# A change to a kernel

A Trainium2 kernel in raw Bass. Each change is traced through the code before it is run; then its result is given, and at the end why.

## The inputs

From the reference program:

~~~python
D_MODEL = 1024
BATCH = 1
SEQ = 1024
DEPTH = 2
N_MIXERS = 2
EXPAND = 2
D_INNER = EXPAND * D_MODEL
HEAD_SIZE = 64
N_HEADS = D_INNER // HEAD_SIZE
LORA_DECAY = 64
LORA_A = 64
LORA_V = 32
N_LERP = 6
CONV_WIDTH = 3
N_RWKV = (DEPTH + 1) // 2
N_CONV = DEPTH // 2
RMS_EPS = 1e-6
GN_EPS = 64e-5
L2_EPS = 1e-12
DEPTH_2 = 1
D_MIX = D_MODEL
ATT_HEADS = 8
ATT_HEAD_DIM = 64
ATT_WIDTH = ATT_HEADS * ATT_HEAD_DIM
KV_LATENT = 128
IDX_HEADS = 8
IDX_DIM = 32
TOPK_MAX = 256
Q_BLOCK = 128
SSM_WIDTH = D_MIX - ATT_WIDTH
GROUP_CH = 16
N_GROUPS = SSM_WIDTH // GROUP_CH
STATE = 64
DT_MIN = 0.001
DT_MAX = 0.1
LN_EPS = 1e-5
DEEPNORM_ALPHA = (2 * DEPTH_2) ** 0.25
DEEPNORM_BETA = (8 * DEPTH_2) ** -0.25
SPLITS = (ATT_WIDTH, KV_LATENT, IDX_HEADS * IDX_DIM, IDX_DIM, IDX_HEADS, ATT_WIDTH, SSM_WIDTH, SSM_WIDTH)
D_IN = sum(SPLITS)
_drawn_inputs = setup_inputs
def setup_inputs(seed=0):
    out = dict(first_inputs(seed))
    for name, value in second_inputs(seed + 1).items():
        if name != "x":
            out[name + "_2"] = value
    return out
def setup_inputs(seed=0):
    import zlib
    import numpy as np
    out = dict(_drawn_inputs(seed))
    spreads = {}
    factors = {'a_w1': 4.399,
     'a_w2': 4.371,
     'a_lnw': 4.951,
     'a_lnb': 4.961,
     'b_norm': 2.926,
     'final_norm': 2.872,
     'kv_norm_g_2': 8.0,
     'w_uk_2': 3.329,
     'w_uv_2': 2.762,
     'log_dt_2': 64.0,
     'a_re_2': 64.0,
     'a_im_2': 64.0,
     'b_re_2': 64.0,
     'b_im_2': 64.0,
     'c_re_2': 64.0,
     'c_im_2': 64.0,
     'b_glu_2': 64.0,
     'ln_b_2': 5.699}
    for name, (base, spread) in spreads.items():
        noise = np.random.default_rng([zlib.crc32(name.encode()), seed]).standard_normal(out[name].shape)
        drawn = base * np.exp(spread * noise) if base else spread * noise
        out[name] = __import__('jax').numpy.asarray(drawn.astype(out[name].dtype))
    for name, factor in factors.items():
        out[name] = (out[name] * factor).astype(out[name].dtype)
    return out
~~~

## The kernel

This version passes the check below. Parts that the changes do not touch are left out, as marked.

~~~python
import math
from contextlib import ExitStack
import concourse.bass as bass
from concourse import mybir
F32 = mybir.dt.float32
F32R = mybir.dt.float32r
ACT = mybir.ActivationFunctionType
ALU = mybir.AluOpType
P = 128
SEQ = 1024
D = 1024
DI = 2048
ND = D // P
NF = DI // P
HEAD = 64
HALF = 512
NHALF = SEQ // HALF
CH = 64
NCH = 4
PASS = NCH * CH
NPASS = HALF // PASS
CONV = 3
# ... lines 23 to 28 left out
    def __init__(self, nc, prefix):
        self.nc, self.prefix = nc, prefix
# ... lines 31 to 41 left out
    k.update((n, scratch[i]) for i, n in enumerate(("b16", "b32", "b64", "work")))
# ... lines 43 to 45 left out
        count = [0]
# ... lines 47 to 50 left out
        def select(t, compare, base, pattern, mult, fill, blocks=None):
# ... lines 52 to 69 left out
        step(nc.gpsimd.tensor_tensor(work[:, :], k["ident"][:, :], work[:, :], ALU.add))
        by_head("center", work)
        for name, base in (("upper_incl", 0), ("upper", -1)):
# ... lines 73 to 93 left out
        def sb(name, shape, dt=F32):
            return ctx.enter_context(nc.sbuf_tensor("a_" + name, shape, dt))
        s = Semaphores(nc, "a_")
        bank = [ctx.enter_context(nc.psum_tensor(f"a_bank{i}", [P, HALF], F32)) for i in range(8)]
# ... lines 98 to 131 left out
        sc = {n: sb("sc_" + n, [P, NCH, CH]) for n in ("Arb", "Aak", "Ark", "M32", "M64")}
# ... lines 133 to 147 left out
        junk = ends[:, 0:2, :].rearrange("p a b -> p (a b)")
        x_tok = d["x"][0].rearrange("(h b q) n -> h q b n", h=SEQ // PASS, q=P)
        w_in = d["a_w_in"][0].rearrange("j (k q) n -> j q k n", q=P)
# ... lines 151 to 153 left out
            def _(sp):
                for i, n in enumerate(VEC):
                    src = d[n][0] if n != "a_rk" else d[n][0].rearrange("h n -> (h n)")
                    sp.dma_start(rows1[i * NF:(i + 1) * NF, :], src.rearrange("(r c) -> r c", c=P)).then_inc(s["rows"], 16)
                sp.dma_start(rows2[0:ND, :], d["a_norm"][0].rearrange("(r c) -> r c", c=P)).then_inc(s["rows"], 16)
                sp.dma_start(rows2[ND:7 * ND, :], d["a_mu"][0].rearrange("j (r c) -> (j r) c", c=P)).then_inc(s["rows"], 16)
                sp.dma_start(lwa1[:, :, w_rows], d["a_w1"][0].rearrange("(k q) n -> q k n", q=P)).then_inc(s["lora1"], 16)
                sp.dma_start(lwa1[:, :, a_rows], d["a_a1"][0].rearrange("(k q) n -> q k n", q=P)).then_inc(s["lora1"], 16)
            @block.tensor
            def _(pe):
                pe.wait_ge(s["rows"], 16 * (len(VEC) + 2))
                pe.wait_ge(s["const"], 1)
                nv, nd = len(VEC) * NF, 7 * ND
                nc.tensor.transpose(bank[0][:, 0:nv], rows1[0:nv, :], k["ident"][0:nv, 0:nv]).then_inc(s["pg"], 1)
                nc.tensor.transpose(bank[1][:, 0:nd], rows2[0:nd, :], k["ident"][0:nd, 0:nd]).then_inc(s["cols"], 1)
# ... lines 169 to 195 left out
            def _(act):
                act.wait_ge(s["const"], 1)
                nc.scalar.activation(t["y"][:, 0:1], k["ident"][:, 0:1], ACT.Copy).then_inc(s["bonus_out"], 1)
# ... lines 199 to 241 left out
                mm, ident = nc.tensor.matmul, k["ident"]
# ... lines 243 to 274 left out
                def keys(m, lo, hi):
                    pe.wait_ge(s["lerps"], m // NF * ND + hi if m == 0 else (m // NF + 1) * ND)
                    r = project(bank[1][:, 0:PASS], 1, lerp[m // NF % 2]["k"], lo, hi)
                    if hi == ND:
                        r.then_inc(s["pk"], 1)
# ... lines 280 to 537 left out
                def keys(m, e):
                    act.wait_ge(s["pk"], m + 1)
                    a(t["ksq"][:, :], bank[1][:, 0:PASS], ACT.Square, scale=e["pc"][:, KK:KK + 1]).then_inc(s["ksq"], 1)
                    a(t["kk"][:, :], bank[1][:, 0:PASS], ACT.Copy, scale=e["pc"][:, KK:KK + 1]).then_inc(s["kr"], 1)
# ... lines 542 to 700 left out
                def keys(m, e):
                    v.wait_ge(s["kf"], m + 1)
                    v.wait_ge(s["kr"], m + 1)
                    tt(t["k2"][:, :], bank[1][:, 0:PASS], t["k2"][:, :], ALU.mult).then_inc(s["k2"], 1)
                    tt(t["as"][:, :], t["as"][:, :], t["kk"][:, :], ALU.mult).then_inc(s["ka"], 1)
                    v.wait_ge(s["eLN"], m + 1)
                    side_by_side(e, 0, t["kk"], t["eLp"])
                    v.wait_ge(s["ka"], m + 1)
                    tt(t["as"][:, :], t["as"][:, :], t["eN"][:, :], ALU.mult).then_inc(s["kan"], 1)
                    v.wait_ge(s["k2"], m + 1)
                    by_chunk(e["K"], t["k2"], t["eN"])
# ... lines 712 to 858 left out
        def sb(name, shape, dt=F32):
            return ctx.enter_context(nc.sbuf_tensor("m_" + name, shape, dt))
        s = Semaphores(nc, "m_")
        bank = [ctx.enter_context(nc.psum_tensor(f"m_bank{i}", [P, HALF], F32)) for i in range(4)]
        wide = [ctx.enter_context(nc.psum_tensor(f"m_wide{i}", [P, HALF], F32)) for i in range(NHALF)]
# ... lines 864 to 925 left out
                                r = nc.tensor.matmul(o[:, b * P:(b + 1) * P], resid[j % 2][:, h * (HALF // P) + b, :], base["ident"][:, :], start=False, stop=(b == HALF // P - 1))
# ... lines 927 to 987 left out
        def sb(name, shape, dt=F32):
            return ctx.enter_context(nc.sbuf_tensor("b_" + name, shape, dt))
        s = Semaphores(nc, "b_")
        bank = [ctx.enter_context(nc.psum_tensor(f"b_bank{i}", [P, HALF], F32)) for i in range(6)]
        wide = ctx.enter_context(nc.psum_tensor("b_wide", [P, SEQ], F32))
# ... lines 993 to 1000 left out
        acc, th, y = sb("acc", [P, HALF]), sb("th", [P, HALF]), sb("y", [P, HALF])
        ht = [sb(f"ht{i}", [P, HALF]) for i in range(2)]
        sq = [sb(f"sq{i}", [P, SEQ]) for i in range(2)]
        rows = sb("rows", [P, P])
        cols = sb("cols", [P, 2 * ND + CONV * NF])
# ... lines 1006 to 1009 left out
        w_in = d["b_w_in"][0].rearrange("(k q) n -> q k n", q=P)
# ... lines 1011 to 1059 left out
                nc.tensor.transpose(bank[0][:, 0:nrow], rows[0:nrow, :], base["ident"][0:nrow, 0:nrow]).then_inc(s["cols"], 1)
                for i in range(4):
                    nc.tensor.transpose(bank[4][:, 0:nrow], rows[0:nrow, :], base["ident"][0:nrow, 0:nrow]).then_inc(s[f"p{i}"], 1)
                nc.tensor.transpose(bank[4][:, 0:nrow], rows[0:nrow, :], base["ident"][0:nrow, 0:nrow]).then_inc(s["pout"], 2)
# ... lines 1064 to 1135 left out
            def _(pool):
                for h in range(NHALF):
                    with pool.Fori(0, NF) as f:
                        pool.wait_ge(s["yL"], f + (h * NF + 1))
                        pool.wait_ge(s["yR"], f + (h * NF + 1))
                        yR_f, yL_f = (t[:, bass.ds(f, 1), :].rearrange("p o n -> p (o n)") for t in (yR, yL))
                        low(nc.gpsimd, yL_f, y[:, :], yR_f).then_inc(s["yL"], 1)
# ... lines 1143 to 1231 left out
SUB = 8
# ... lines 1233 to 1235 left out
AH, AD = 8, 64
IH, IDIM = 8, 32
TOPK = 256
NB = SEQ // P
ALPHA = 2.0 ** 0.25
LN_EPS = 1e-5
OFF_Q, OFF_C, OFF_QI, OFF_KI, OFF_WI, OFF_GA, OFF_U, OFF_GS = 0, 512, 640, 896, 928, 936, 1448, 1960
SSM = 512
LEAST = -3.4028234663852886e38
MASKED = -1e30
# ... lines 1246 to 1249 left out
class Chain:
    def __init__(self, eng, sem):
        self.eng, self.sem, self.n = eng, sem, 0
    def __call__(self, ins):
# ... lines 1254 to 1260 stand in the diff
        with ExitStack() as ctx:
# ... lines 1262 to 1268 stand in the diff
            bb1, bb2 = sb("bb1", [P, GRP, GCH]), sb("bb2", [P, GRP, GCH])
# ... lines 1270 to 1275 left out
            def sp1(name, shape):
                return sub.enter_context(nc.sbuf_tensor("s_" + name, shape, F32))
            bank = [sub.enter_context(nc.psum_tensor(f"s_bank{i}", [P, HALF], F32)) for i in range(5)]
            wide = sub.enter_context(nc.psum_tensor("s_wide", [P, 2 * HALF], F32))
# ... lines 1280 to 1289 left out
            with nc.Block() as block:
                @block.sync
                def _(sp):
                    sp.dma_start(wu[:, :, :], w_in[:, :, OFF_U:OFF_U + SSM]).then_inc(s["wu"], 16)
                    for n, t in (("a_re_2", ar), ("a_im_2", ai)):
                        for h in range(2):
                            sp.dma_start(t[:, h * STATES:(h + 1) * STATES], d[n][0]).then_inc(s["ld"], 16)
                    sp.dma_start(dt[:, :], d["log_dt_2"][0].rearrange("(g o) -> g o", o=1)).then_inc(s["ld"], 16)
                    for n, t in (("b_re_2", b1[0:64]), ("b_im_2", b1[64:128]), ("b_im_2", b2[0:64]), ("b_re_2", b2[64:128])):
                        sp.dma_start(t, d[n][0].rearrange("g p c -> p g c")).then_inc(s["ldb"], 16)
                    for n, t in (("c_re_2", ca[:, :, 0:64]), ("c_im_2", ca[:, :, 64:128]), ("c_im_2", cb[:, :, 0:64]), ("c_re_2", cb[:, :, 64:128])):
                        sp.dma_start(t, d[n][0].rearrange("g c p -> (g c) p").rearrange("(b q) p -> q b p", q=P)).then_inc(s["ldc"], 16)
                    sp.dma_start(dr[:, :], d["d_skip_2"][0]).then_inc(s["ldd"], 16)
                @block.gpsimd
                def _(pool):
                    ch = Chain(pool, s["jm"])
                    ch(nc.gpsimd.memset(jm[:, :], 0.0))
                    ch(nc.gpsimd.affine_select(out=jm[:, :], in_=jm[:, :], compare_op=ALU.not_equal, fill=1.0, base=64, pattern=[[-1, P]], channel_multiplier=1))
                    ch(nc.gpsimd.affine_select(out=jm[:, :], in_=jm[:, :], compare_op=ALU.not_equal, fill=-1.0, base=-64, pattern=[[-1, P]], channel_multiplier=1))
                    nc.gpsimd.memset(t4[:, :, :], 0.0)
                    nc.gpsimd.memset(xb[:, :, :], 0.0).then_inc(s["zero"], 1)
# ... lines 1311 to 1322 left out
                            m = nc.tensor.transpose(bank[2 + i][:, b * P:(b + 1) * P], t[:, b, :], base["ident"][:, :])
                        m.then_inc(s["cT"], 1)
                    pe.wait_ge(s["ldd"], 16)
                    nc.tensor.transpose(bank[4][0:GCH, 0:GRP], dr[:, :], base["ident"][0:GRP, 0:GRP]).then_inc(s["dT"], 1)
                    pe.wait_ge(s["pw"], 1)
                    for i in range(NK):
                        m = nc.tensor.transpose(wide[:, i * GRP:(i + 1) * GRP], pw[:, i, :], base["ident"][0:GRP, 0:GRP])
# ... lines 1330 to 1343 left out
                def _(v):
# ... lines 1345 to 1400 left out
                    ch(tt(bb1[:, :, :], bb1[:, :, :], t3, ALU.add))
# ... lines 1402 to 1410 stand in the diff
            a4 = sb("a4", [P, NK, GB])
            u4 = sb("u4", [P, GB, SUB, GCH])
            bs = sb("bs", [P, GB, GCH])
            stb, cm, t9 = sb("stb", [P, GB, SUB, GCH]), sb("cm", [P, GB, SUB + 1, GCH]), sb("t9", [P, GB, SUB + 1, GCH])
            us, bm = sb("us", [P, GB, NSUB]), sb("bm", [P, GB, P])
            kl = t9[0:GCH, :, :, :].rearrange("p g k c -> p (g k c)")[:, 0:GB * P].rearrange("p (g c) -> p g c", c=P)
            proj = ctx.enter_context(nc.psum_tensor("s_proj", [P, SEQ], F32))
# ... lines 1418 to 1422 left out
            with nc.Block() as block:
                @block.sync
                def _(sp):
                    with sp.Fori(0, GRP // GB) as gb:
                        for i, o in enumerate(PROJ):
                            sp.wait_ge(s["proj"], gb * len(PROJ) + i + 1)
                            sp.dma_start(wp[i][:, :, :], w_in[:, :, bass.ds(gb * P + o, P)]).then_inc(s[f"wp{i}"], 16)
                        sp.wait_ge(s["kl"], gb + 1)
                        for i in range(SUB):
                            sp.dma_start(t4[i * GCH:(i + 1) * GCH, :, (SUB - 1 - i) * GCH:], kl[:, :, 0:(i + 1) * GCH]).then_inc(s["t4"], 16)
# ... lines 1433 to 1451 left out
                            m = nc.tensor.transpose(turned[:, g * P:(g + 1) * P], u4[:, g, :, :].rearrange("p i c -> p (i c)"), base["ident"][:, :])
# ... lines 1453 to 1455 left out
                            m = nc.tensor.transpose(turned_b[:, g * P:(g + 1) * P], stb[:, g, :, :].rearrange("p i c -> p (i c)"), base["ident"][:, :])
# ... lines 1457 to 1508 left out
                def _(v):
                    tt, ts, stt = nc.vector.tensor_tensor, nc.vector.tensor_scalar, nc.vector.scalar_tensor_tensor
                    with v.Fori(0, GRP // GB) as gb:
# ... lines 1512 to 1553 left out
                        ts(y2[:, :, bass.ds(gb * GB * GCH, GB * GCH)].rearrange("p i (g c) -> p g i c", c=GCH),
                           y_out[:, :].rearrange("p (g i c) -> p g i c", g=GB, c=GCH), 1.0, None, ALU.mult).then_inc(s["y2"], 1)
            s.give_back()
        with ExitStack() as ctx:
            def sb(name, shape, dt=F32):
                return ctx.enter_context(nc.sbuf_tensor("g_" + name, shape, dt))
            s = Semaphores(nc, "g_")
            bank = [ctx.enter_context(nc.psum_tensor(f"g_bank{i}", [P, SEQ], F32)) for i in range(4)]
            NE = SSM // P
            yT = sb("yT", [P, NE, SEQ])
            wg = sb("wg", [P, NE, 2 * SSM])
            ws = sb("ws", [P, ND, SSM])
            rows = sb("rows", [2 * NE, P])
            bias = sb("bias", [P, 2 * NE])
            hbias = sb("hbias", [P, 2 * NE])
# ... lines 1569 to 1580 stand in the diff
                        for n in steps:
                            k, hf = divmod(n, NHALF)
                            t = slice(hf * HALF, (hf + 1) * HALF)
                            m = nc.tensor.matmul(bank[2 + e % 2][:, t], ws[:, k, e * P:(e + 1) * P], xT[:, k, t], start=(k == 0), stop=(k == ND - 1))
                        if steps[-1] == ND * NHALF - 1:
# ... lines 1586 to 1592 stand in the diff
                        for e in range(NE):
                            m = nc.tensor.transpose(bank[j % 2][:, e * P:(e + 1) * P], y2[:, j, e * P:(e + 1) * P], base["ident"][:, :])
                        m.then_inc(s["yTp"], 1)
                        if j == 0:
                            pe.wait_ge(s["ws"], 16)
                        if j == SUB // 2:
                            pe.wait_ge(s["bias"], 1)
# ... lines 1600 to 1605 stand in the diff
                            if e:
# ... lines 1607 to 1612 left out
                        if e + 2 < NE:
                            pe.wait_ge(s["out2"], e + 1)
# ... lines 1615 to 1626 stand in the diff
                        if e:
                            act.wait_ge(s["out0"], e)
                        nc.scalar.activation(th[:, :], bank[1][:, :], ACT.Tanh, scale=0.5, bias=hbias[:, NE + e:NE + e + 1]).then_inc(s["out1"], 1)
# ... lines 1630 to 1632 left out
                        nc.scalar.activation(sg[:, :], bank[2 + e % 2][:, :], ACT.Tanh, scale=0.5).then_inc(s["tg"], 1)
                @block.vector
                def _(v):
                    tt, ts, stt = nc.vector.tensor_tensor, nc.vector.tensor_scalar, nc.vector.scalar_tensor_tensor
                    v.wait_ge(s["bT"], 1)
# ... lines 1638 to 1654 stand in the diff
                        v.wait_ge(s["p0"], e + 1)
                        stt(th[:, :], bank[0][:, :], bias[:, e:e + 1], th[:, :], ALU.add, ALU.mult).then_inc(s["val"], 1)
                        v.wait_ge(s["tg"], e + 1)
                        ch(ts(sg[:, :], sg[:, :], 0.5, 0.5, ALU.mult, ALU.add))
                        tt(sg[:, :], bank[2 + e % 2][:, :], sg[:, :], ALU.mult).then_inc(s["out2"], 1)
# ... lines 1660 to 1667 stand in the diff
        s = Semaphores(nc, "t_")
        big = [ctx.enter_context(nc.psum_tensor(f"t_big{i}", [P, SEQ], F32)) for i in range(2)]
# ... lines 1670 to 1678 stand in the diff
        wuv = sb("wuv", [P, AH, AD])
        with ExitStack() as sub:
            def sb2(name, shape, dt=F32):
                return sub.enter_context(nc.sbuf_tensor("tp_" + name, shape, dt))
# ... lines 1683 to 1688 left out
            with nc.Block() as block:
                @block.sync
                def _(sp):
# ... lines 1692 to 1705 stand in the diff
                    m.then_inc(s["pwuk"], 1)
                    pe.wait_ge(s["csq"], 1)
                    for hf in range(NHALF):
                        t = slice(hf * HALF, (hf + 1) * HALF)
# ... lines 1710 to 1716 stand in the diff
                            pe.wait_ge(s["ql"], h - 1)
                        for hf in range(NHALF):
                            t = slice(hf * HALF, (hf + 1) * HALF)
# ... lines 1720 to 1722 left out
                    for b in range(NB):
                        m = nc.tensor.transpose(tp[:, b * P:(b + 1) * P], cT[:, b * P:(b + 1) * P], base["ident"][:, :])
                    m.then_inc(s["pck"], 1)
# ... lines 1726 to 1732 stand in the diff
                        act.wait_ge(s["pql"], h + 1)
                        nc.scalar.activation(ql[:, h, :], big[h % 2][:, :], ACT.Copy).then_inc(s["ql"], 1)
                    for k in range(NQ):
                        if k >= 2:
                            act.wait_ge(s["ga"], k - 1)
                        nc.scalar.activation(gt[k % 2][:, :], gaT[:, k, :], ACT.Tanh, scale=0.5).then_inc(s["tga"], 1)
                    act.wait_ge(s["pck"], 1)
                    nc.scalar.activation(ck[:, :, :].rearrange("p b c -> p (b c)"), tp[:, :], ACT.Copy).then_inc(s["ck"], 1)
# ... lines 1741 to 1748 stand in the diff
                    ts(rs[:, :], tp[:, :], 1.0 / P, RMS_EPS, ALU.mult, ALU.add).then_inc(s["cms"], 1)
                    v.wait_ge(s["crms"], 1)
                    nc.vector.reciprocal(rs[:, :], rs[:, :]).then_inc(s["crs"], 1)
# ... lines 1752 to 1757 stand in the diff
                        v.wait_ge(s["gas"], k + 1)
                        tt(gaT[:, k, :], gaT[:, k, :], gt[k % 2][:, :], ALU.mult).then_inc(s["ga"], 1)
# ... lines 1760 to 1780 stand in the diff
                @block.tensor
                def _(pe):
                    def scores(k):
                        b, h = divmod(k, AH)
                        if k >= 2:
                            pe.wait_ge(s["sm"], k - 1)
# ... lines 1787 to 1804 stand in the diff
                    def values(k):
                        pe.wait_ge(s["pT"], k + 1)
# ... lines 1807 to 1811 left out
                    def expand(k):
# ... lines 1813 to 1816 left out
                        if h == 0 and b:
                            pe.wait_ge(s["mixed"], b)
                        nc.tensor.matmul(po[1][:, 0:AD], oT[k % 2][:, :], wuv[:, h, :], start=True, stop=True).then_inc(s["o"], 1)
                    def turn_heads(b):
                        pe.wait_ge(s["att"], (b + 1) * AH)
                        for j in range(NQ):
                            m = nc.tensor.transpose(po[1][:, j * P:(j + 1) * P], att[:, j * P:(j + 1) * P], base["ident"][:, :])
# ... lines 1824 to 1826 left out
                    for k in range(SLOTS):
# ... lines 1828 to 1831 left out
                        if k:
# ... lines 1833 to 1840 stand in the diff
                @block.scalar
                def _(act):
                    def softmax(k):
# ... lines 1844 to 1846 left out
                        nc.scalar.activation(p, p, ACT.Exp, bias=nmx[:, h:h + 1], accum_out=den[:, h:h + 1]).then_inc(s["exp"], 1)
                    def normalise(k):
# ... lines 1849 to 1853 left out
                        nc.scalar.activation(att[:, h * AD:(h + 1) * AD], po[1][:, 0:AD], ACT.Copy, scale=den[:, h:h + 1]).then_inc(s["att"], 1)
                    softmax(0)
                    for k in range(SLOTS):
# ... lines 1857 to 1860 left out
# ... lines 1861 to 1910 stand in the diff
                    tt, ts, stt = nc.vector.tensor_tensor, nc.vector.tensor_scalar, nc.vector.scalar_tensor_tensor
                    ch = Chain(v, s["v"])
                    def softmax(k):
                        b, h = divmod(k, AH)
                        n = keys(b)
                        if b < B0:
                            v.wait_ge(s["causal"], b + 1)
                        v.wait_ge(s["sc"], k + 1)
# ... lines 1919 to 1922 left out
                        nc.vector.tensor_tensor_reduce(out=sm[k % 2][:, 0:n], in0=big[k % 2][:, 0:n], in1=mb[b % 2][:, 0:n], scale=1.0, scalar=LEAST,
# ... lines 1924 to 1940 stand in the diff
                        nc.vector.reciprocal(den[:, h:h + 1], den[:, h:h + 1]).then_inc(s["rden"], 1)
                    def gate(b):
                        v.wait_ge(s["attT"], b + 1)
                        tt(mixed[:, 0:NQ, b * P:(b + 1) * P], po[1][:, :].rearrange("p (j t) -> p j t", t=P), gaT[:, :, b * P:(b + 1) * P], ALU.mult).then_inc(s["mixed"], 1)
                    softmax(0)
                    for k in range(SLOTS):
                        b, h = divmod(k, AH)
                        if k + 1 < SLOTS and h < AH - 1:
# ... lines 1949 to 1955 stand in the diff
# ... lines 1956 to 1960 left out
def output_block(nc, d, xT, base, mixed, out):
    with ExitStack() as ctx:
        def sb(name, shape, dt=F32):
            return ctx.enter_context(nc.sbuf_tensor("o_" + name, shape, dt))
        s = Semaphores(nc, "o_")
        bank = [ctx.enter_context(nc.psum_tensor(f"o_bank{i}", [P, D], F32)) for i in range(2)]
# ... lines 1967 to 1972 left out
        with nc.Block() as block:
            @block.sync
            def _(sp):
                for k in range(ND):
                    sp.dma_start(wo[:, k, :], d["w_out_2"][0].rearrange("(k q) n -> q k n", q=P)[:, k, :]).then_inc(s[f"wo{k}"], 16)
                sp.dma_start(lg[:, :], d["ln_g_2"][0].rearrange("(o n) -> o n", o=1).to_broadcast([P, D])).then_inc(s["ln"], 16)
                sp.dma_start(lb[:, :], d["ln_b_2"][0].rearrange("(o n) -> o n", o=1).to_broadcast([P, D])).then_inc(s["ln"], 16)
                for b in range(NB):
                    sp.wait_ge(s["res"], b + 1)
                    sp.dma_start(out[0, b * P:(b + 1) * P, :], r[b % 2][:, :]).then_inc(s[f"out{b % 2}"], 16)
                for i in range(2):
                    sp.wait_ge(s[f"out{i}"], 16 * NB // 2)
# ... lines 1985 to 2014 left out
            def _(v):
                tt, ts, stt = nc.vector.tensor_tensor, nc.vector.tensor_scalar, nc.vector.scalar_tensor_tensor
# ... lines 2017 to 2031 left out
def rwkv_conv_hybrid_program(nc, d, out):
    yd = nc.dram_tensor("rwkv_out", (DI, SEQ), F32, kind="Internal").ap()
    with ExitStack() as ctx:
        base = {n: ctx.enter_context(nc.sbuf_tensor("base_" + n, [P, P], F32)) for n in ("ident", "ones")}
        rwkv_block(nc, d, yd, base)
        xT = ctx.enter_context(nc.sbuf_tensor("xT", [P, ND, SEQ], F32))
# ... lines 2038 to 2047 stand in the diff
# ... lines 2048 to 2064 left out
~~~

## The check

Each version is built for the chip and then run in the instruction-level simulator with its race detector on. The run must end, and the outputs must be finite and agree with the reference within bounds. A version can fail by a data race, a semaphore race, a deadlock, NaN or inf, wrong values, a read of memory that it has not written, or a refusal by the build. The simulator fills memory that was never written with NaN and refuses most reads of bytes that still belong to an earlier tile. The race detector takes semaphore waits and drains, with what follows from them, as order. Queue order serves between TensorE's matmuls and transposes, except in the row-tile case below; on another engine it does not order a compute instruction's write after an earlier compute instruction's read, whatever the distance. It also counts as data races, when nothing orders them, two engines on one PSUM bank and 32-partition quadrant, reads included; two matmuls from different row tiles of one tiling mode into one bank and quadrant; and two Pool instructions in which different Q7 cores both read or both write the same 16 partitions, the cores being counted from each operand's start partition. A wait on an engine's compute instruction covers its earlier compute instructions. Most reads of SBUF or PSUM bytes last written under another tensor's name are refused, padding included.

## Change 1, to the kernel above

~~~diff
--- before.py
+++ after.py
@@ -1254,7 +1254,44 @@
         self.n += 1
         ins.then_inc(self.sem, 1)
         self.eng.wait_ge(self.sem, self.n)
-def s5_block(nc, d, xT, base, mixed, latent, gate_a):
+B0 = TOPK // P
+NI = NB - B0
+GROUPS = ((2, 3), (4, 5), (6, 7))
+UNIT = 2.0 ** 100
+def keys(b):
+    return (b + 1) * P
+def score_of(sel, b):
+    first = sum(keys(i) for i in range(B0, b))
+    return sel["score"][:, first:first + keys(b)]
+BITS_BEFORE = 8
+BITS_AFTER = ([(0, i) for i in range(8, 23)], [(0, i) for i in range(23, 32)] + [(1, i) for i in range(0, 4)], [(1, i) for i in range(4, 10)], [])
+BITS_PRELIM = range(10, 16)
+BITS_1 = range(16, 32)
+SLOT_2 = 12
+class Search:
+    def __init__(self, nc, v, s, sel, junk):
+        self.nc, self.v, self.s, self.sel, self.junk = nc, v, s, sel, junk
+        self.counted, self.updated = 0, 0
+    def bit(self, g, i):
+        nc, v, s, sel = self.nc, self.v, self.s, self.sel
+        if self.updated:
+            v.wait_ge(s["thr"], self.updated)
+        for b in GROUPS[g]:
+            col = slice(b - B0, b - B0 + 1)
+            if self.counted >= 2:
+                v.wait_ge(s["count"], self.counted - 1)
+            nc.vector.tensor_scalar(self.junk[self.counted % 2][:, 0:keys(b)], score_of(sel, b), sel["thr"][:, col].bitcast(F32), None,
+                                    ALU.is_ge, ALU.add, accum_out=sel["cnt"][:, col]).then_inc(s["count"], 1)
+            self.counted += 1
+        cols = slice(GROUPS[g][0] - B0, GROUPS[g][-1] - B0 + 1)
+        v.wait_ge(s["count"], self.counted)
+        place = 31 - i
+        self.updated += 1
+        nc.vector.tensor_scalar(sel["flip"][:, cols], sel["cnt"][:, cols], TOPK - 0.5, -1.0 if i == 0 else 2.0 ** place, ALU.is_lt, ALU.mult).then_inc(s["flip"], 1)
+        v.wait_ge(s["flip"], self.updated)
+        nc.vector.scalar_tensor_tensor(sel["thr"][:, cols], sel["flip"][:, cols], (1 << 30) if i == 0 else (1 << place) >> 1, sel["thr"][:, cols],
+                                       ALU.bitwise_xor, ALU.bitwise_xor).then_inc(s["thr"], 1)
+def s5_block(nc, d, xT, base, mixed, latent, gate_a, sel):
     w_in = d["w_in_2"][0].rearrange("(k q) n -> q k n", q=P)
     with ExitStack() as outer:
         y2 = outer.enter_context(nc.sbuf_tensor("s_y2", [P, SUB, SSM], F32))
@@ -1262,7 +1299,8 @@
             def sb(name, shape, dt=F32):
                 return ctx.enter_context(nc.sbuf_tensor("s_" + name, shape, dt))
             s = Semaphores(nc, "s_")
-            u2 = sb("u2", [P, SUB, SSM])
+            u2 = y2
+            nul = sb("nul", [P, 4])
             NK = 32
             FR, FI, RE, IM, LRE, LIM = 0, 1, 2, 11, 20, 26
             aT = sb("aT", [P, NK, GRP])
@@ -1402,9 +1440,9 @@
                     ch(tt(bb2[:, :, :], b2[:, :, :], fr, ALU.mult))
                     ch(tt(t3, b1[:, :, :], fi, ALU.mult))
                     ch(tt(bb2[:, :, :], bb2[:, :, :], t3, ALU.subtract))
-                    nc.vector.memset(y2[:, 0, 0:1], 0.0).then_inc(s["y2"], 1)
-                    nc.vector.memset(y2[:, 0, 1:2], 0.0).then_inc(s["proj_out"], 1)
-                    nc.vector.memset(y2[:, 0, 2:3], 0.0).then_inc(s["proj"], 3)
+                    nc.vector.memset(nul[:, 0:1], 0.0).then_inc(s["y2"], 1)
+                    nc.vector.memset(nul[:, 1:2], 0.0).then_inc(s["proj_out"], 1)
+                    nc.vector.memset(nul[:, 2:3], 0.0).then_inc(s["proj"], 3)
             sub.close()
             turned, turned_b, levels = (ctx.enter_context(nc.psum_tensor("s_" + n, [P, GB * P], F32)) for n in ("turned", "turned_b", "levels"))
             klag, y_out = turned, turned_b
@@ -1569,12 +1607,32 @@
             g1 = [sb(f"g1{i}", [P, SSM]) for i in range(2)]
             th = sb("th", [P, SEQ])
             sg = sb("sg", [P, SEQ])
+            kiT = sb("kiT", [P, SEQ])
+            wi = sb("wi", [P, NB, IH])
+            rl = sb("rl", [P, 4, HALF])
+            qiT = latent[:, 1:3, :]
+            def halves(b):
+                parts = 1 if keys(b) <= HALF else 2
+                return [slice(i * keys(b) // parts, (i + 1) * keys(b) // parts) for i in range(parts)]
+            pieces = [(b, h, t) for b in range(B0, NB) for h in range(IH) for t in halves(b)]
+            PER = len(pieces) // SUB
+            def last_piece(b):
+                return max(n for n, piece in enumerate(pieces) if piece[0] == b)
             with nc.Block() as block:
                 @block.sync
                 def _(sp):
                     sp.dma_start(rows[:, :], d["b_glu_2"][0].rearrange("(r c) -> r c", c=P)).then_inc(s["rows"], 16)
+                    for r in range(P // IDIM):
+                        sp.dma_start(kiT[r * IDIM:(r + 1) * IDIM, :], latent[0:IDIM, 3, :]).then_inc(s["kiT"], 16)
+                    sp.dma_start(ws[:, :, :], w_in[:, :, OFF_GS:OFF_GS + SSM]).then_inc(s["ws"], 16)
                     sp.dma_start(wg[:, :, :], d["w_glu_2"][0].rearrange("(k q) n -> q k n", q=P)).then_inc(s["wg"], 16)
-                    sp.dma_start(ws[:, :, :], w_in[:, :, OFF_GS:OFF_GS + SSM]).then_inc(s["ws"], 16)
+                @block.gpsimd
+                def _(pool):
+                    for b in range(B0, NB):
+                        pool.wait_ge(s["acc"], last_piece(b) + 1)
+                        t = score_of(sel, b)[:, b * P:keys(b)]
+                        nc.gpsimd.affine_select(out=t, in_=t, compare_op=ALU.is_ge, fill=LEAST / 2, base=0,
+                                                pattern=[[-1, P]], channel_multiplier=1).then_inc(s["causal"], 1)
                 @block.tensor
                 def _(pe):
                     def gate(e, steps):
@@ -1586,7 +1644,21 @@
                             m.then_inc(s["p2"], 1)
                     pe.wait_ge(s["rows"], 16)
                     nc.tensor.transpose(bank[3][:, 0:2 * NE], rows[:, :], base["ident"][0:2 * NE, 0:2 * NE]).then_inc(s["bT"], 1)
+                    for b in range(NB):
+                        m = nc.tensor.transpose(bank[1][:, b * P:(b + 1) * P], latent[:, 3, b * P:(b + 1) * P], base["ident"][:, :])
+                    m.then_inc(s["pwi"], 1)
+                    def logits(n):
+                        b, h, t = pieces[n]
+                        if n >= 2:
+                            pe.wait_ge(s["rl"], n - 1)
+                        rows = slice((h % 4) * IDIM, (h % 4 + 1) * IDIM)
+                        nc.tensor.matmul(bank[n % 2][:, HALF:HALF + t.stop - t.start], qiT[rows, h // 4, b * P:(b + 1) * P], kiT[rows, t], start=True, stop=True).then_inc(s["logit"], 1)
+                    pe.wait_ge(s["qi"], 1)
+                    pe.wait_ge(s["kiT"], 16 * (P // IDIM))
+                    pe.wait_ge(s["wi"], 1)
                     for j in range(SUB):
+                        for n in range(j * PER, (j + 1) * PER):
+                            logits(n)
                         pe.wait_ge(s["gelu"], j + 1)
                         if j >= 2:
                             pe.wait_ge(s["yT"], j - 1)
@@ -1600,6 +1672,7 @@
                         gate(j // (SUB // 2), range(j % 4 * 4, j % 4 * 4 + 4))
                     pe.wait_ge(s["wg"], 16)
                     pe.wait_ge(s["yT"], SUB)
+                    pe.wait_ge(s["rl"], len(pieces))
                     pe.wait_ge(s["bias"], 1)
                     for e in range(NE):
                         for i, (w, rhs, nk, o) in enumerate(((wg, yT, NE, 0), (wg, yT, NE, SSM))):
@@ -1615,12 +1688,24 @@
                             gate(e + 2, range(ND * NHALF))
                 @block.scalar
                 def _(act):
+                    def relu(n):
+                        b, h, t = pieces[n]
+                        wide = t.stop - t.start
+                        act.wait_ge(s["logit"], n + 1)
+                        if n >= 4:
+                            act.wait_ge(s["acc"], n - 3)
+                        nc.scalar.activation(rl[:, n % 4, 0:wide], bank[n % 2][:, HALF:HALF + wide], ACT.Relu).then_inc(s["rl"], 1)
+                    nc.scalar.activation(qiT, qiT, ACT.Copy, scale=IDIM ** -0.5).then_inc(s["qi"], 1)
                     for j in range(SUB):
                         if j >= 2:
                             act.wait_ge(s["gelu"], j - 1)
                         nc.scalar.activation(g1[j % 2][:, :], y2[:, j, :], ACT.Square).then_inc(s["sq"], 1)
+                        for n in range(j * PER, j * PER + PER // 2):
+                            relu(n)
                         act.wait_ge(s["arg"], j + 1)
                         nc.scalar.activation(g1[j % 2][:, :], g1[j % 2][:, :], ACT.Tanh).then_inc(s["th"], 1)
+                        for n in range(j * PER + PER // 2, (j + 1) * PER):
+                            relu(n)
                     for e in range(NE):
                         act.wait_ge(s["p1"], e + 1)
                         act.wait_ge(s["hbias"], 1)
@@ -1638,17 +1723,41 @@
                     nc.vector.tensor_copy(bias[:, :], bank[3][:, 0:2 * NE]).then_inc(s["bias"], 1)
                     v.wait_ge(s["bias"], 1)
                     ts(hbias[:, :], bias[:, :], 0.5, None, ALU.mult).then_inc(s["hbias"], 1)
+                    nc.vector.memset(sel["thr"][:, :], 0).then_inc(s["thr0"], 1)
+                    v.wait_ge(s["pwi"], 1)
+                    ts(wi[:, :, :], bank[1][:, :].rearrange("p (b n) -> p b n", n=P)[:, :, OFF_WI - OFF_KI:OFF_WI - OFF_KI + IH], IH ** -0.5, None, ALU.mult).then_inc(s["wi"], 1)
+                    v.wait_ge(s["wi"], 1)
                     ch = Chain(v, s["v"])
+                    def weigh(n):
+                        b, h, t = pieces[n]
+                        o, x, w = score_of(sel, b)[:, t], rl[:, n % 4, 0:t.stop - t.start], wi[:, b, h:h + 1]
+                        v.wait_ge(s["rl"], n + 1)
+                        if h == 0:
+                            ts(o, x, w, None, ALU.mult).then_inc(s["acc"], 1)
+                        else:
+                            before = n - len(halves(b)) + 1
+                            v.wait_ge(s["acc"], before)
+                            stt(o, x, w, o, ALU.mult, ALU.add).then_inc(s["acc"], 1)
+                    search = Search(nc, v, s, sel, [rl[:, 2 * i:2 * i + 2, :].rearrange("p a n -> p (a n)") for i in range(2)])
                     for j in range(SUB):
                         g = g1[j % 2][:, :]
                         v.wait_ge(s["sq"], j + 1)
                         ch(ts(g, g, GELU_C0 * GELU_C1, GELU_C0, ALU.mult, ALU.add))
                         tt(g, g, y2[:, j, :], ALU.mult).then_inc(s["arg"], 1)
+                        for n in range(j * PER, j * PER + PER // 2):
+                            weigh(n)
                         v.wait_ge(s["th"], j + 1)
                         ch(ts(g, g, 0.5, 0.5, ALU.mult, ALU.add))
                         tt(y2[:, j, :], y2[:, j, :], g, ALU.mult).then_inc(s["gelu"], 1)
+                        for n in range(j * PER + PER // 2, (j + 1) * PER):
+                            weigh(n)
                         v.wait_ge(s["yTp"], j + 1)
                         nc.vector.tensor_copy(yT[:, :, j::SUB], bank[j % 2][:, 0:SSM].rearrange("p (e c) -> p e c", c=P)).then_inc(s["yT"], 1)
+                    v.wait_ge(s["acc"], len(pieces))
+                    v.wait_ge(s["thr0"], 1)
+                    v.wait_ge(s["causal"], NI)
+                    for i in range(0, BITS_BEFORE):
+                        search.bit(0, i)
                     for e in range(NE):
                         v.wait_ge(s["out1"], e + 1)
                         ch(ts(th[:, :], th[:, :], 0.5, 0.5, ALU.mult, ALU.add))
@@ -1660,8 +1769,10 @@
                         v.wait_ge(s["out2"], e + 1)
                         v.wait_ge(s["val"], e + 1)
                         tt(mixed[:, NE + e, :], th[:, :], sg[:, :], ALU.mult).then_inc(s["out0"], 1)
+                        for g, i in BITS_AFTER[e]:
+                            search.bit(g, i)
             s.give_back()
-def attention_block(nc, d, xT, base, mixed, latent, gaT):
+def attention_block(nc, d, xT, base, mixed, latent, gaT, sel):
     with ExitStack() as ctx:
         def sb(name, shape, dt=F32):
             return ctx.enter_context(nc.sbuf_tensor("t_" + name, shape, dt))
@@ -1670,9 +1781,8 @@
         tp = ctx.enter_context(nc.psum_tensor("t_tp", [P, SEQ], F32))
         po = [ctx.enter_context(nc.psum_tensor(f"t_po{i}", [P, HALF], F32)) for i in range(2)]
         NQ = AH * AD // P
-        qT, qiT = mixed[:, 0:NQ, :], latent[:, 1:3, :]
-        kiT = sb("kiT", [P, SEQ])
-        wi = sb("wi", [P, NB, IH])
+        qT = mixed[:, 0:NQ, :]
+        junk = [sb(f"junk{i}", [P, SEQ]) for i in range(2)]
         cT = sb("cT", [P, SEQ])
         ck = sb("ck", [P, NB, P])
         ql = sb("ql", [P, AH, SEQ])
@@ -1692,14 +1802,8 @@
                     sp.dma_start(wuk[:, :, :], d["w_uk_2"][0].rearrange("h c e -> c h e")).then_inc(s["wuk"], 16)
                     sp.dma_start(wuv[:, :, :], d["w_uv_2"][0].rearrange("h c e -> c h e")).then_inc(s["wuv"], 16)
                     sp.dma_start(kvg[:, :], d["kv_norm_g_2"][0].rearrange("(c o) -> c o", o=1)).then_inc(s["kvg"], 16)
-                    for r in range(P // IDIM):
-                        sp.dma_start(kiT[r * IDIM:(r + 1) * IDIM, :], latent[0:IDIM, 3, :]).then_inc(s["kiT"], 16)
-                    sp.wait_ge(s["kiT"], 16 * (P // IDIM))
                 @block.tensor
                 def _(pe):
-                    for b in range(NB):
-                        m = nc.tensor.transpose(big[1][:, b * P:(b + 1) * P], latent[:, 3, b * P:(b + 1) * P], base["ident"][:, :])
-                    m.then_inc(s["pwi"], 1)
                     pe.wait_ge(s["wuk"], 16)
                     for h in range(AH // 2):
                         m = nc.tensor.transpose(po[1][:, h * P:(h + 1) * P], wuk[:, 2 * h:2 * h + 2, :].rearrange("p a b -> p (a b)"), base["ident"][:, :])
@@ -1710,7 +1814,6 @@
                         m = nc.tensor.matmul(tp[:, t], base["ones"][:, :], sg[:, t], start=True, stop=True)
                     m.then_inc(s["css"], 1)
                     pe.wait_ge(s["wukT"], 1)
-                    pe.wait_ge(s["wi"], 1)
                     for h in range(AH):
                         r = slice((h % 2) * AD, (h % 2 + 1) * AD)
                         if h >= 2:
@@ -1726,7 +1829,6 @@
                 @block.scalar
                 def _(act):
                     nc.scalar.activation(sg[:, :], latent[:, 0, :], ACT.Square).then_inc(s["csq"], 1)
-                    nc.scalar.activation(qiT, qiT, ACT.Copy, scale=IDIM ** -0.5)
                     act.wait_ge(s["cms"], 1)
                     nc.scalar.activation(rs[:, :], rs[:, :], ACT.Sqrt).then_inc(s["crms"], 1)
                     for h in range(AH):
@@ -1741,8 +1843,6 @@
                 @block.vector
                 def _(v):
                     tt, ts, stt = nc.vector.tensor_tensor, nc.vector.tensor_scalar, nc.vector.scalar_tensor_tensor
-                    v.wait_ge(s["pwi"], 1)
-                    ts(wi[:, :, :], big[1][:, :].rearrange("p (b n) -> p b n", n=P)[:, :, OFF_WI - OFF_KI:OFF_WI - OFF_KI + IH], IH ** -0.5, None, ALU.mult).then_inc(s["wi"], 1)
                     v.wait_ge(s["pwuk"], 1)
                     nc.vector.tensor_copy(wukT[:, :, :].rearrange("p a b -> p (a b)"), po[1][:, :]).then_inc(s["wukT"], 1)
                     v.wait_ge(s["css"], 1)
@@ -1752,6 +1852,9 @@
                     v.wait_ge(s["crs"], 1)
                     v.wait_ge(s["kvg"], 16)
                     stt(cT[:, :], latent[:, 0, :], kvg[:, 0:1], rs[:, :], ALU.mult, ALU.mult).then_inc(s["cT"], 1)
+                    search = Search(nc, v, s, sel, junk)
+                    for i in BITS_PRELIM:
+                        search.bit(1, i)
                     for k in range(NQ):
                         v.wait_ge(s["tga"], k + 1)
                         ts(gt[k % 2][:, :], gt[k % 2][:, :], 0.5, 0.5, ALU.mult, ALU.add).then_inc(s["gas"], 1)
@@ -1760,21 +1863,15 @@
         with ExitStack() as sub:
             def sb3(name, shape, dt=F32):
                 return sub.enter_context(nc.sbuf_tensor("tb_" + name, shape, dt))
-            rl = [sb3(f"rl{i}", [P, SEQ]) for i in range(2)]
-            score = [sb3(f"score{i}", [P, SEQ]) for i in range(2)]
-            top = sb3("top", [P, 8])
+            same, upto = sb3("same", [P, SEQ]), sb3("upto", [P, SEQ])
+            above, room = sb3("above", [P, NI]), sb3("room", [P, NI])
             mb = [sb3(f"mb{i}", [P, SEQ]) for i in range(2)]
             sm = [sb3(f"sm{i}", [P, SEQ]) for i in range(2)]
             pT = [sb3(f"pT{i}", [P, SEQ]) for i in range(2)]
             oT = [sb3(f"oT{i}", [P, P]) for i in range(2)]
             att = sb3("att", [P, AH * AD])
             mx, nmx, den = (sb3(n, [P, AH]) for n in ("mx", "nmx", "den"))
-            B0 = TOPK // P
-            NI = NB - B0
             SLOTS = NB * AH
-            ISLOTS = NI * IH
-            def keys(b):
-                return (b + 1) * P
             def pieces(n):
                 return [slice(a, min(a + HALF, n)) for a in range(0, n, HALF)]
             with nc.Block() as block:
@@ -1787,18 +1884,10 @@
                         for t in pieces(keys(b)):
                             m = nc.tensor.matmul(big[k % 2][:, t], ql[:, h, b * P:(b + 1) * P], cT[:, t], start=True, stop=True)
                         m.then_inc(s["sc"], 1)
-                    def index(k):
-                        b, h = divmod(k, IH)
-                        pe.wait_ge(s["pT"], k + 1)
-                        rows = slice((h % 4) * IDIM, (h % 4 + 1) * IDIM)
-                        for t in pieces(keys(b + B0)):
-                            m = nc.tensor.matmul(tp[:, t], qiT[rows, h // 4, (b + B0) * P:(b + B0 + 1) * P], kiT[rows, t], start=True, stop=True)
-                        m.then_inc(s["logit"], 1)
                     def turn(k):
                         pe.wait_ge(s["exp"], k + 1)
                         if k:
                             pe.wait_ge(s["pT"], k)
-                            pe.wait_ge(s["rl"], min(k, ISLOTS))
                         for j in range(k // AH + 1):
                             m = nc.tensor.transpose(tp[:, j * P:(j + 1) * P], sm[k % 2][:, j * P:(j + 1) * P], base["ident"][:, :])
                         m.then_inc(s["tr"], 1)
@@ -1833,8 +1922,6 @@
                             expand(k - 1)
                         if k + 2 < SLOTS:
                             scores(k + 2)
-                        if k < ISLOTS:
-                            index(k)
                         values(k)
                     expand(SLOTS - 1)
                     turn_heads(NB - 1)
@@ -1861,50 +1948,20 @@
                         nc.scalar.activation(pT[k % 2][:, 0:keys(b)], tp[:, 0:keys(b)], ACT.Copy).then_inc(s["pT"], 1)
                         if k + 1 < SLOTS:
                             softmax(k + 1)
-                        if k < ISLOTS:
-                            act.wait_ge(s["logit"], k + 1)
-                            if k >= 2:
-                                act.wait_ge(s["isum"], k - 1)
-                            logits = rl[k % 2][:, 0:keys(b + B0)]
-                            nc.scalar.activation(logits, tp[:, 0:keys(b + B0)], ACT.Relu).then_inc(s["rl"], 1)
                         if k:
                             normalise(k - 1)
                         act.wait_ge(s["pv"], k + 1)
                         if k >= 2:
                             act.wait_ge(s["o"], k - 1)
                         nc.scalar.activation(oT[k % 2][:, :], po[0][:, 0:P], ACT.Copy).then_inc(s["oT"], 1)
-                        if k < ISLOTS:
-                            act.wait_ge(s["rl"], k + 1)
-                            nc.scalar.activation(logits, logits, ACT.Copy, scale=wi[:, b + B0, h:h + 1]).then_inc(s["wrl"], 1)
                     normalise(SLOTS - 1)
                 @block.gpsimd
                 def _(pool):
-                    def index(k):
-                        b, h = divmod(k, IH)
-                        logits, total = rl[k % 2][:, 0:keys(b + B0)], score[b % 2][:, 0:keys(b + B0)]
-                        pool.wait_ge(s["wrl"], k + 1)
-                        if h == 0:
-                            if b >= B0:
-                                pool.wait_ge(s["chosen"], b - B0 + 1)
-                            nc.gpsimd.tensor_copy(total, logits).then_inc(s["isum"], 1)
-                        else:
-                            pool.wait_ge(s["isum"], k)
-                            nc.gpsimd.tensor_tensor(total, total, logits, ALU.add).then_inc(s["isum"], 1)
-                    for b in range(NB):
-                        if b > B0:
-                            pool.wait_ge(s["causal"], b)
-                        if b >= B0:
-                            for h in range(IH):
-                                index((b - B0) * IH + h)
-                        tb = slice(b * P, (b + 1) * P)
-                        if b < B0:
-                            nc.gpsimd.memset(mb[b][:, 0:keys(b)], 0.0).then_inc(s["mb0"], 1)
-                            pool.wait_ge(s["mb0"], b + 1)
-                            t, fill = mb[b], MASKED
-                        else:
-                            pool.wait_ge(s["isum"], (b - B0 + 1) * IH)
-                            t, fill = score[b % 2], LEAST / 2
-                        nc.gpsimd.affine_select(out=t[:, tb], in_=t[:, tb], compare_op=ALU.is_ge, fill=fill, base=0,
+                    for b in range(B0):
+                        nc.gpsimd.memset(mb[b][:, 0:keys(b)], 0.0).then_inc(s["mb0"], 1)
+                        pool.wait_ge(s["mb0"], b + 1)
+                        t = mb[b][:, b * P:keys(b)]
+                        nc.gpsimd.affine_select(out=t, in_=t, compare_op=ALU.is_ge, fill=MASKED, base=0,
                                                 pattern=[[-1, P]], channel_multiplier=1).then_inc(s["causal"], 1)
                 @block.vector
                 def _(v):
@@ -1924,17 +1981,23 @@
                                                        op0=ALU.add, op1=ALU.max, accum_out=mx[:, h:h + 1]).then_inc(s["sm"], 1)
                         v.wait_ge(s["sm"], k + 1)
                         ts(nmx[:, h:h + 1], mx[:, h:h + 1], -1.0, None, ALU.mult).then_inc(s["nmx"], 1)
+                    search = Search(nc, v, s, sel, junk)
                     def choose(b, h):
-                        sc = score[b % 2][:, 0:keys(b)]
-                        if h == 1:
-                            v.wait_ge(s["causal"], b + 1)
-                        steps, parts = TOPK // 8, AH - 1
-                        for i in range((h - 1) * steps // parts, h * steps // parts):
-                            ch(nc.vector.max(top[:, :], sc))
-                            ch(nc.vector.match_replace(sc, top[:, :], sc, LEAST))
-                        if h == parts:
-                            ts(mb[b % 2][:, 0:keys(b)], sc, LEAST, MASKED, ALU.not_equal, ALU.mult).then_inc(s["chosen"], 1)
-                            v.wait_ge(s["chosen"], b - B0 + 1)
+                        n, i = keys(b), b - B0
+                        sc, t = score_of(sel, b), sel["thr"][:, i:i + 1].bitcast(F32)
+                        eq, up, out = same[:, 0:n], upto[:, 0:n], mb[b % 2][:, 0:n]
+                        if h == AH - 4:
+                            if search.updated:
+                                v.wait_ge(s["thr"], search.updated)
+                            ch(ts(up, sc, t, None, ALU.is_gt, ALU.add, accum_out=above[:, i:i + 1]))
+                            ts(room[:, i:i + 1], above[:, i:i + 1], -UNIT, TOPK * UNIT, ALU.mult, ALU.add)
+                            ch(ts(eq, sc, t, UNIT, ALU.is_equal, ALU.mult))
+                        if h == AH - 3:
+                            ch(nc.vector.tensor_tensor_scan(up, eq, eq, 0.0, ALU.add, ALU.bypass))
+                            ch(stt(eq, up, room[:, i:i + 1], eq, ALU.is_le, ALU.mult))
+                        if h == AH - 2:
+                            ch(ts(out, sc, t, -UNIT, ALU.is_le, ALU.mult))
+                            ch(tt(out, out, eq, ALU.add))
                     def invert(k):
                         b, h = divmod(k, AH)
                         v.wait_ge(s["exp"], k + 1)
@@ -1949,7 +2012,11 @@
                             softmax(k + 1)
                         if h == 1 and b:
                             gate(b - 1)
-                        if B0 <= b + 1 < NB and h:
+                        if k < len(BITS_1):
+                            search.bit(1, BITS_1[k])
+                        if 0 <= k - SLOT_2 < 32:
+                            search.bit(2, k - SLOT_2)
+                        if B0 <= b + 1 < NB:
                             choose(b + 1, h)
                         if k + 1 < SLOTS and h == AH - 1:
                             softmax(k + 1)
@@ -2038,10 +2105,13 @@
         with nc.sbuf_tensor("rs", [P, SEQ], F32) as rs:
             mix_block(nc, d, yd, xT, rs, base)
             conv_block(nc, d, xT, rs, base)
+        sel = {"score": ctx.enter_context(nc.sbuf_tensor("sel_score", [P, sum(keys(b) for b in range(B0, NB))], F32))}
+        for n, dt in (("cnt", F32), ("thr", mybir.dt.int32), ("flip", mybir.dt.int32)):
+            sel[n] = ctx.enter_context(nc.sbuf_tensor("sel_" + n, [P, NI], dt))
         mixed = ctx.enter_context(nc.sbuf_tensor("mixed", [P, ND, SEQ], F32))
         latent, gate_a = (ctx.enter_context(nc.sbuf_tensor(n, [P, AH * AD // P, SEQ], F32)) for n in ("latent", "gate_a"))
-        s5_block(nc, d, xT, base, mixed, latent, gate_a)
-        attention_block(nc, d, xT, base, mixed, latent, gate_a)
+        s5_block(nc, d, xT, base, mixed, latent, gate_a, sel)
+        attention_block(nc, d, xT, base, mixed, latent, gate_a, sel)
         output_block(nc, d, xT, base, mixed, out)
 _INS = ["x", "a_norm", "a_mu", "a_w_in", "a_w0", "a_w1", "a_w2", "a_a0", "a_a1", "a_a2", "a_kk", "a_ka", "a_rk",
         "a_lnw", "a_lnb", "a_w_out", "b_norm", "b_w_in", "b_conv", "b_w_out", "final_norm",
~~~

### Trace

1. Hunks in order.
- `Search`, `keys`, `score_of` and the bit tables become module level. Semaphores used: `count`, `flip`, `thr`.
- `s5_block`: `u2 = y2`; three credit memsets move to `nul`.
- `g_` block, buffers and DMA: new `kiT`, `wi`, `rl[P,4,512]`; `ws` is loaded before `wg`; Pool masks `score`.
- `g_` block, compute: PE forms logits in `bank[n%2][:, 512:]`, ACT applies relu, Vector weighs and searches.
- `t_` first block: `kiT`, `wi` and the `qiT` scaling are removed; `junk` is added; a `Search` runs `BITS_PRELIM`.
- `t_` second block: `index` and the Pool sum are removed; `same`, `upto`, `above`, `room` are added; a second `Search` runs; `choose` is rewritten.
- Top level: `sel` tensors `score`, `cnt`, `thr`, `flip`.

2. `u2 = y2`. Can the output of a group overwrite inputs still needed? The final write covers columns `gb*GB*GCH` onward. The lines that write and read `u2` are left out, so the order inside one `gb` cannot be settled here. The `nul` memsets write separate columns and are never read, and they no longer touch the aliased buffer.

3. Pieces. keys(b) for b=2..7 are 384, 512, 640, 768, 896, 1024, giving 1,1,2,2,2,2 halves. Times 8 heads that is 8+8+16*4=80, so PER=10. Widths are at most 512, inside one PSUM bank.

4. PSUM in `g_`. Each `bank[i]` is 4 KiB, so four of them are the eight banks. Logits use the upper 2 KiB of `bank[0]` and `bank[1]`; the y transposes use `[:, 0:512]`, which is another bank. Heads use different row tiles (`(h%4)*32`). Do two such matmuls meet in one bank? n and n+2 share it, and before n+2 PE waits `rl >= n+1`, so relu(n), and matmul n before it, are complete. The wi transposes fill both halves of `bank[1]`, and `pe.wait_ge(s["wi"], 1)` stands before the first logit and the first y transpose. The gate matmuls use banks 2 and 3; `bias` is awaited at j=4 before `bank[3]`. These are ordered.

5. Slot and progress trace, j=0.
- ACT: Square, relu 0..4, `arg>=1`, Tanh, relu 5..9. relu(4) wants acc 1, which is weigh(0), issued after `arg`.
- Vector: weigh 0..4 wants rl up to 5, then `th>=1`. Tanh comes after relu(4), whose needs are met.
- relu(9) wants acc 6, weigh(5), placed after `gelu`. weigh(9) wants rl 10.
- PE: logits(9) wants rl 8, then `gelu>=1`, then yTp.
- Middle trip j=4: relu(40) wants acc 37, weigh(36), issued by Vector in the second half of j=3 before its yTp wait. Last: relu(79) wants acc 76, weigh(75), ahead of yTp 8.

No cycle appears.

6. weigh. `before = n - len(halves(b)) + 1`: at b=4, h=1, first half, n=18, previous n=16, so the wait is acc 17. That covers the same columns. The h=0 piece writes fresh bytes. Pool waits `last_piece(b)+1` before masking, and Vector waits causal 6 before searching. `kiT` is read after 64, all four DMAs. The qi scaling signals `qi` and writes chunks 1:3, while the DMA and transposes read chunk 3.

7. `Search` in `g_`. `rl` serves as junk after acc 80, and Vector had already waited rl 80. bit(0,0): counts 1 and 2, wait count 2, flip 1, thr 1. bit(0,1): waits thr 1; the third count waits count>=2, the fourth count>=3. The junk and `cnt` reuse are covered. There is one `Search` object in this block, on fresh `g_` semaphores. Its bits: group 0 gets 8+15+9=32; group 1 gets 4+6=10, then 6 prelim, then 16, making 32.

8. Threshold values. thr starts at 0. With fewer than 256 scores at or above zero, flip=-1, xored with 1<<30, gives 0xBFFFFFFF, a negative trial; otherwise 0x40000000. Later bits clear or keep one and propose the next, and the last proposes `1>>1`=0. The bit pattern search is sound, and -1.0 avoids the unrepresentable 2^31.

9. `Search` in attention. Two objects are made: `search = Search(nc, v, s, sel, junk)` in the first `t_` block and again in the second. Both take `s`, built once by `s = Semaphores(nc, "t_")`. Between the last printed statement of the first Vector body, `tt(gaT...)`, and `with ExitStack() as sub:` the old line numbers run 1759, 1760, so no new `Semaphores` or `give_back` stands there. The first search runs 6 bits over GROUPS[1]=(4,5): count ends at 12, flip at 6, thr at 6. The second has `self.counted, self.updated = 0, 0`.

10. Does a new Block start semaphores from zero? The kernel itself relies on the opposite: in `s_` the first Block gives `proj` 3 credits, and the second Block's sync waits `gb * len(PROJ) + i + 1` against them before its first load. Values therefore carry over.

11. Hand run of the second object, k=0, `search.bit(1, 16)`. updated=0, so there is no thr wait. Two counting `tensor_scalar` instructions go out with accumulators cnt[:,2] and cnt[:,3]. Then `v.wait_ge(s["count"], 2)`, while count is already 12. It passes at once. The next instruction reads `sel["cnt"][:, 2:4]` for `flip`. Nothing orders that read after the accumulator writes; the Trainium skill's Vector page says a same-engine read after write needs a semaphore and that DRAIN does not make it safe. Next `v.wait_ge(s["flip"], 1)` meets 6 and passes, so `scalar_tensor_tensor` reads `flip` unordered. At k=1, thr>=1 is met by 6 as well, so the counting reads `thr` unordered.

12. Could another wait cover it? Between the counting instructions and the flip op only the count wait is issued. The stale credit lasts until counted reaches 12; the count wait at k=5 asks for 12 and is still met by the old value. Even beyond that, each wait lags by 12 increments throughout. `choose`, with `wait_ge(s["thr"], search.updated)`, lags by 6 too.

13. Remaining places. `choose(2,h)` at h=4..6: `above` is waited through `ch`; the `room` write has no increment, but the following `ch` on `eq` covers it. The scan output feeds `stt` through `ch`. The `out` pair is chained before softmax(8). Chain on `s["v"]` appears in only one printed `t_` block, so it has no carried count there. The removed `index`, `rl`, `isum`, `wrl` and `chosen` waits leave with their increments. The new operands of `Search` and `choose` are F32 or int32 in SBUF on Vector, and Pool touches SBUF only.

14. Weighing. The aliasing of `u2` rests on unseen lines. The reset counters over semaphores that keep 12, 6 and 6 are certain on every schedule: the first unordered access is the `flip` instruction's read of `cnt` at k=0 in the second attention block. The forecast is a data race on `sel_cnt`. A semaphore race is less likely, since the increments come from one engine; wrong values would only be seen if the detector stayed silent.

Verdict before the run: it fails with a data race (chance of passing: 4 in 100).

### Result

The version failed with a data race.

~~~text
RaceCondition: Single-core race (core 0)
READ(sel_cnt) without proper synchronization with prior op WRITE(sel_cnt) which is DVE instruction #4687, but this READ is only synchronized with DVE instructions through #4685.
Prior Instruction I-47307 : DVE TensorScalarPtr out=[dt.float32@t_junk0_set:[[1024, 128], [1, 640]], dt.float32@sel_cnt_set+2:[[6, 128], [1, 1]]] in=[dt.float32@sel_score_set+896:[[4224, 128], [1, 640]], dt.float32@sel_thr_set+2:[[6, 128], [1, 1]]] op0=AluOpType.is_ge reverse0=False op1=AluOpType.add reverse1=False apply_transpose=False is_tensor_scalar_addr=False is_scalar_tensor_tensor=False is_tensor_tensor_scan=False negate_second_output=False  update:S[t_count]++1
Current Instruction I-47310 : DVE TensorScalarPtr wait:S[t_count]>=2 out=[dt.int32@sel_flip_set+2:[[6, 128], [1, 2]]] in=[dt.float32@sel_cnt_set+2:[[6, 128], [1, 2]], 255.5, 32768] op0=AluOpType.is_lt reverse0=False op1=AluOpType.mult reverse1=False apply_transpose=False is_tensor_scalar_addr=False is_scalar_tensor_tensor=False is_tensor_tensor_scan=False negate_second_output=False  update:S[t_flip]++1
~~~

## Trying a fix

Steps 9 to 11 found this. The message's wait `S[t_count]>=2` stands on I-47310, which reads `sel_cnt` at +2. I-47307, the 640-key count, wrote it into `t_junk0`. The 32768 is 2**15, bit 16, the second object's first. Its `count`, `flip` and `thr` targets all start too low.

~~~diff
--- before.py
+++ after.py
@@ -1983,4 +1983,5 @@
                         ts(nmx[:, h:h + 1], mx[:, h:h + 1], -1.0, None, ALU.mult).then_inc(s["nmx"], 1)
                     search = Search(nc, v, s, sel, junk)
+                    search.counted, search.updated = len(BITS_PRELIM) * len(GROUPS[1]), len(BITS_PRELIM)
                     def choose(b, h):
                         n, i = keys(b), b - B0
~~~

The second object now starts at 12 counts and 6 updates, so bit 16 waits for count 14, flip 7 and thr 7, and `choose` waits for the true thr total. The junk parity continues, since 12 is even. No target exceeds its increments, so no deadlock arises. The remaining risk is a fault hidden so far: the rewritten `choose`, its mask values, or an ordering in left-out lines of the attention block. Chance of passing: 85 in 100.

The patched version passed the check.

The pass bears out that offsets of 12 and 6 order the second object's accesses; it does not single out any one wait, and the patched version was not run on a chip. The patch cures the fault and gives up nothing of the change. Two phrases need correcting. "wrote it into `t_junk0`": the count goes to `sel_cnt_set+2`, and `t_junk0` takes the comparison output. "thr 7": bit 16 waits for `thr` 6, and bit 17 for 7.

## Why change 1 failed

The deciding rule is that queue order does not make a same-engine read after write safe. It rests on the check and on the Trainium skill's VectorE page. Before the change `ch` waited for each `max` and `match_replace`.

A chip is likely harmed too (not run). That page found that one intervening op removes the stale read, and one separates the named pair. Column 3 of `cnt`, and `flip`, are read by the very next Vector instruction.

The trace in hindsight. Steps 9 to 11 decided it and named the right pair.

False steps:
- Step 7, "the third count waits count>=2, the fourth count>=3". `self.counted - 1` gives 1 and 2.
- Step 13, "chained before softmax(8)". `choose(2, h)` does its work at k=12 to 14, and the first softmax that uses that mask is `softmax(16)`.
- Step 8, "Later bits clear or keep one". That holds for a trial that is not negative. After 0xBFFFFFFF the bit on trial is 0, and a low count sets it.
- Step 11, at k=1 "the counting reads `thr` unordered". The `thr` wait is indeed met by the old value, but `softmax(2)` stands before that `bit` call. Its `v.wait_ge(s["sm"], k + 1)` waits on a later Vector instruction and so covers the `thr` write of k=0.

None of these touches the finding. Step 12's k=5 and its lags of 12 and 6 recount correctly.

Step 2 rested on left-out lines. The patched version keeps `u2 = y2`, so the check accepts that aliasing.

To carry over. When a helper object that counts semaphore increments in Python is constructed again, check whether its semaphores are fresh. If they keep their values, compare its first wait target with the count already reached.
